# A change to a kernel

A Trainium2 kernel in raw Bass. Each change is traced through the code before it is run; then its result is given, and at the end why.

## The inputs

From the reference program:

~~~python
D_MODEL = 1024
BATCH = 1
SEQ = 256
DEPTH = 1
CHUNK = 64
Q_BLOCK = 128
EPS = 1e-6
FOX_HEADS = 4
FOX_DIM = 128
GDN_HEADS = 4
GDN_DK = 128
GDN_DV = 128
GDN_CONV = 4
SB_HEADS = 4
SB_DIM = 128
MEM_TOKENS = 256
MEM_HEADS = 4
MEM_DIM = 128
D_FF = 2816
FFN_CONV = 3
N_BRANCH = 3
FOX_W = FOX_HEADS * FOX_DIM
GDN_KW = GDN_HEADS * GDN_DK
GDN_VW = GDN_HEADS * GDN_DV
SB_W = SB_HEADS * SB_DIM
MEM_W = MEM_HEADS * MEM_DIM
IN_SPLITS = (
    FOX_W, FOX_W, FOX_W, FOX_HEADS,
    GDN_KW, GDN_KW, GDN_VW, GDN_HEADS, GDN_HEADS, GDN_VW,
    SB_W, SB_W, SB_W,
    N_BRANCH * D_MODEL,
)
N_IN = sum(IN_SPLITS)
RET_WIDTH = D_MODEL // 2
RET_HEADS = 4
RET_HEAD_DIM = RET_WIDTH // RET_HEADS
CONV_WIDTH = D_MODEL - RET_WIDTH
CONV_GROUPS = 8
CONV_K = 3
MIX_WIDTH = RET_WIDTH + CONV_WIDTH
IN_COLS = 4 * RET_WIDTH + 3 * CONV_WIDTH
CHUNK_2 = 128
ROPE_BASE = 10000.0
N_GROUPS = 8
EXPERTS_PER_GROUP = 8
N_EXPERTS = N_GROUPS * EXPERTS_PER_GROUP
TOP_K = 2
MOE_BLOCK = 128
def setup_inputs(seed=0):
    out = dict(first_inputs(seed))
    for name, value in second_inputs(seed + 1).items():
        if name != "x":
            out[name + "_2"] = value
    return out
def setup_inputs(seed=0):
    import zlib
    import numpy as np
    out = dict(_drawn_inputs(seed))
    spreads = {}
    factors = {'fox_qnorm': 5.192,
     'fox_knorm': 7.632,
     'gdn_onorm': 3.56,
     'gate_bias': 8.0,
     'norm_xq': 8.0,
     'norm_mem': 8.0,
     'mq_norm': 8.0,
     'mk_norm': 8.0,
     'ffn_conv_b': 4.565,
     'ret_gn_w_2': 5.577,
     'norm2_w_2': 3.207,
     'router_g_b_2': 8.0,
     'router_e_b_2': 8.0,
     'final_norm_w_2': 2.845}
    for name, (base, spread) in spreads.items():
        noise = np.random.default_rng([zlib.crc32(name.encode()), seed]).standard_normal(out[name].shape)
        drawn = base * np.exp(spread * noise) if base else spread * noise
        out[name] = __import__('jax').numpy.asarray(drawn.astype(out[name].dtype))
    for name, factor in factors.items():
        out[name] = (out[name] * factor).astype(out[name].dtype)
    return out
~~~

## The kernel

This version passes the check below. Parts that the changes do not touch are left out, as marked.

~~~python
from contextlib import ExitStack
import numpy as np
import concourse.bass as bass
from concourse import mybir
ALU = mybir.AluOpType
ACT = mybir.ActivationFunctionType
F32 = mybir.dt.float32
I32 = mybir.dt.int32
BF16 = mybir.dt.bfloat16
F32R = mybir.dt.float32r
AX = mybir.AxisListType.X
P = 128
T = 256
TT = T // P
D = 1024
DC = D // P
H = 4
CHUNK = 64
# ... lines 19 to 26 left out
SCALE = P ** -0.5
# ... lines 28 to 30 left out
UNIT = 2048
RAW = 5
HIGH = 3
def columns(*parts):
    at, n = {}, 0
    for name, width in parts:
        at[name] = slice(n, n + width)
        n += width
    return at, n
C1, NC1 = columns(("ident", P), ("ones", 256), ("inv1024", P), ("eps", 1), ("before", P), ("slots", CAP),
                  ("outranks", E), ("steps", MAXPASS - 1),
# ... lines 42 to 48 stand in the diff
                  ("conv2", 12), ("rows", 3))
# ... lines 50 to 55 stand in the diff
    UNITS += [f"U{_c}" for _c in (2 * _j + 2, 2 * _j + 3) if _c < FC] + [f"D{_j}"]
_d = UNITS.index("D0")
UNITS[_d:_d + 2] = ["U4", "D0"]
UNITS += [f"{_w}{_u}" for _w in ("q2", "k2", "v2", "gc2", "u2", "gb2", "g2", "o20", "o21") for _u in range(2)]
ORDER = {name: n for n, name in enumerate(UNITS)}
def program(nc, c1_in, c2_in, sm_in, rb_in, x_in, mem_in, dense_in, rows_w_in, router_w_in, final_w_in, experts_in, out):
    with ExitStack() as ctx:
        sems = {}
        def sem(name):
            if name not in sems:
                sems[name] = ctx.enter_context(nc.semaphore(name))
            return sems[name]
# ... lines 68 to 70 left out
        psum = ctx.enter_context(nc.psum_tensor("psum", [P, 8, 512], F32))
        warm_out = ctx.enter_context(nc.sbuf_tensor("warm_out", [P, 16], F32))
        last_pass_i = ctx.enter_context(nc.sbuf_tensor("last_pass_i", [P, 1], I32))
        def half(v, w=T):
            return v.rearrange("p (a b) -> p a b", b=w)
        def placed(name, at, shape, dtype=F32):
# ... lines 77 to 81 left out
        def carve(stage, at, *parts):
            tensors = {}
            for name, *shape in parts:
                tensors[name] = placed(f"{stage}_{name}", at, shape)
                at += int(np.prod(shape))
            return tensors, at
        A, FREE = carve("a", 0, ("gdn_qk", H, 2, T), ("gdn_v", H, T), ("kd", 2 * H, 2, P), ("k_in", 2 * H, P),
                        ("k_tail", 2 * H, P), ("eg", H, T))
        RING = FREE
        raw = carve("w", RING, ("raw", RAW, UNIT))[0]["raw"]
# ... lines 92 to 95 left out
        B, LATE = carve("all", RINGS_END, ("c1", C1_EARLY), ("sm", NSM), ("rb", 72), ("c1_late", NC1 - C1_EARLY),
                        ("x", DC, T), ("h", DC, T), ("h_lo", DC, T),
                        ("sq", DC, T))
        c1, c1_late, sm, rb, x, h, sq = (B[k] for k in ("c1", "c1_late", "sm", "rb", "x", "h", "sq"))
        H_AT = LATE - 3 * DC * T
        h_high, h_low = rounded("h_high", H_AT, DC, T), rounded("h_low", H_AT + DC * T, DC, T)
        AB, _ = carve("a", LATE, ("t", 2 * H, P), ("u", 2 * H, P), ("fox_q", H, T), ("fox_k", H, T), ("fox_v", TT, 512),
# ... lines 103 to 119 left out
        yb = rounded("yb_high", LATE + 9 * W4, H, T), rounded("yb_low", LATE + 8 * W4, H, T)
# ... lines 121 to 125 left out
        M, _ = carve("m", LATE, ("mem", DC, T), ("hm_hi", DC, T), ("hm_lo", DC, T), ("q", H, T), ("k", H, T), ("v", TT, 512),
# ... lines 127 to 131 left out
        F, _ = carve("f", LATE + DC * T, ("y", 3, 2, T), ("sa", 3, T), ("act", 2, T), ("act_hi", 4, T), ("act_lo", 4, T),
# ... lines 133 to 136 left out
        R, _ = carve("r", LATE, ("cat", DC, T), ("q", H, T), ("k", H, T), ("kraw", H, T), ("v", TT, 512), ("qraw", H, T),
# ... lines 138 to 142 left out
        R_G = LATE + DC * T + 6 * W4
        R_END = -(-_ // 8) * 8
        r_gained = rounded("r_gained_high", R_G, DC, T), rounded("r_gained_low", R_END, DC, T)
        X, X_END = carve("x", LATE, ("lg", TT, 72), ("one_g", TT, 8), ("el", TT, E), ("r", TT, 64),
                     ("gate", TT, E), ("member", TT, E), ("rank", TT, E), ("htok", TT, D), ("s", TT, GROUP * CAP),
                     ("sg", TT, GROUP * P), ("xt", DC, P), ("sil", P), ("act", P), ("actT", P), ("yb", T),
                     ("scat", T), ("count", 80))
        X["zero"] = placed("x_zero", X_END, (P,), BF16)
        X_END += P // 2
# ... lines 152 to 158 stand in the diff
            s = C1[name]
            n = s.stop - s.start if n is None else n
            at = s.start + lo
            return c1[base:base + rows, at:at + n] if at < C1_EARLY else c1_late[base:base + rows, at - C1_EARLY:at - C1_EARLY + n]
# ... lines 163 to 165 left out
        ident = C("ident")
        class Banks:
            def __init__(self, name, banks):
                self.banks, self.name, self.units = banks, name, {}
            def fill(self, pe, unit):
                n = len(self.units)
                self.units[unit] = n
                b, use = n % len(self.banks), n // len(self.banks)
                if use:
                    pe.wait_ge(sem(f"{self.name}_empty{b}"), use)
                return psum[:, self.banks[b], :]
            def filled(self, ins, unit):
                ins.then_inc(sem(f"{self.name}_full{self.units[unit] % len(self.banks)}"), 1)
# ... lines 179 to 189 left out
            def wait(self, eng, unit):
                n = self.units[unit]
                eng.wait_ge(*self.full(unit))
                return psum[:, self.banks[n % len(self.banks)], :]
            def release(self, eng, unit):
                eng.sem_inc(sem(f"{self.name}_empty{self.units[unit] % len(self.banks)}"), 1)
# ... lines 196 to 198 left out
        aux = Banks("aux", (4, 5, 6, 7))
# ... lines 200 to 250 left out
        def _(pe):
# ... lines 252 to 261 left out
            HI = (h_high, h_low)
# ... lines 263 to 270 left out
            def unit(name, src=HI, ready=None, order=range(DC), by_chunk=False, between=None):
                w, seen = parts(name, DC), [0]
                ps = half(proj.fill(pe, name))
                for k, i in [(k, i) for k in order for i in range(2)] if by_chunk else [(k, i) for i in range(2) for k in order]:
                    if between and (k, i) == (order[0], 1):
                        between()
                    chunk_ready(ready, k, seen)
                    last = product(ps[:, i, :], chunk_of(w, k, slice(i * P, (i + 1) * P)), chunk_of(src, k, slice(None)),
                                   k == order[0] and not (by_chunk and i), k == order[-1], skip_group_check=by_chunk)
                proj.filled(last, name)
                done[name] = proj.full(name)
            def unit_tok(name, src=HI, between=None):
                w = parts(name, DC)
                ps = half(proj.fill(pe, name))
                for t in range(TT):
                    for k in range(DC):
                        last = product(ps[:, t, :], chunk_of(src, k, slice(t * P, (t + 1) * P)), chunk_of(w, k, slice(None)),
                                       k == 0, k == DC - 1)
                    if t == 0 and between:
                        between()
                proj.filled(last, name)
                done[name] = proj.full(name)
# ... lines 293 to 492 left out
            def state_o(n):
                t, po = n // 2, CHUNK * (n % 2)
                ps = aux.fill(pe, f"o{n}")
                pe.wait_ge(sem("gdn_vnew"), n + 1)
                for hd in range(H if n else 0):
                    mm(ps[:, hd * CHUNK:(hd + 1) * CHUNK], A["state"][:, hd, :],
                       A["gdn_qk"][:, hd, 0, n * CHUNK:(n + 1) * CHUNK], start=(hd == 0), stop=False,
                       skip_group_check=True)
# ... lines 501 to 507 left out
            def state_d(n):
                t, po = n // 2, CHUNK * (n % 2)
                ps = aux.fill(pe, f"dS{n}")
                pe.wait_ge(sem("gdn_vnew"), n + 1)
                for hd in range(H):
                    un = t * H + hd
                    last = mm(ps[:, hd * P:(hd + 1) * P], A["k_tail"][po:po + CHUNK, un, :],
                              A["vnew"][po:po + CHUNK, hd * P:(hd + 1) * P], start=True, stop=True)
                aux.filled(last, f"dS{n}")
# ... lines 517 to 523 stand in the diff
                def middle():
                    for hd in (2 * (lv // 3), 2 * (lv // 3) + 1):
# ... lines 526 to 530 left out
            def gate(b, hf, p):
                unit(f"g{b}{hf}{p}")
            def o_unit(b, hf, p, src, ready):
                unit_o(f"o{b}", 2 * hf + p, src, ready)
            def branch(b, src, ready, steps):
                steps = iter(steps)
                def step():
                    f = next(steps, None)
                    if f:
# ... lines 540 to 547 stand in the diff
                        step()
            branch("a", ya, "ya", [
# ... lines 550 to 634 left out
            def down(j):
# ... lines 636 to 648 left out
                done[f"D{j}"] = aux.full("down3") if ends else (sem("ffn_act_used"), 2 * j + 2)
# ... lines 650 to 652 left out
            for c in range(4, FC, 2):
                if c + 2 < FC:
                    up(c + 2)
# ... lines 656 to 675 stand in the diff
                q, k = R["q"][:, hd, :], R["k"][:, hd, :]
                mm(ps[:, 0:T], k[:, 0:P], q, start=True, stop=True)
                aux.filled(mm(ps[:, T:384], k[:, P:T], q[:, P:T], start=True, stop=True), f"rs{hd}")
# ... lines 679 to 747 left out
            turn_h(0, 1, 2, 3)
# ... lines 749 to 759 stand in the diff
            keep_x(bank_of["htok00"], bank_of["htok10"])
# ... lines 761 to 766 left out
            def add_zeros(n):
                for z in range(n):
                    mm(psum[:, z % 4, 0:P], X["zero"][:, 0:P], X["zero"][:, 0:P], start=False, stop=False,
                       skip_group_check=True)
# ... lines 771 to 787 left out
            def gate_up(i, j, first=False):
                pe.wait_ge(sem(f"gu_loaded{j}"), 16 * GU_PIECES[j] if first else (i + LOADED_BY[j]) * 16)
                for k in range(DC):
# ... lines 791 to 793 left out
                        pe.wait_ge(sem("xt_lo_kept" if k < DC // 2 else "xt_hi_kept"), k // 2 % 2 + 1)
# ... lines 795 to 801 stand in the diff
                                  X["xt"][:, k, CAP * j:CAP * (j + 1)],
                                  expert_gu(j, k)[:, :, s * P:(s + 1) * P], start=(k == 0), stop=(k == DC - 1))
                    if first and j == 0 and k in (1, 3, 5):
                        last.then_inc(sem("gate_up"), 1)
                last.then_inc(sem("gate_up"), 1)
            def group_pass(i, first=False):
# ... lines 808 to 821 left out
                for j in range(GROUP):
# ... lines 823 to 827 left out
                    for t in range(TT):
                        last = nc.tensor.transpose(psum[:, 7, 256 + t * P:256 + (t + 1) * P],
                                                   X["sg"][:, t, j * P:(j + 1) * P], ident)
# ... lines 831 to 837 stand in the diff
                    if first or j >= 2:
                        pe.wait_ge(sem(f"dn_loaded{j}"), (i + DN_PIECES[j]) * 16)
                    for c in range(4):
                        if j == 3 and c == 2:
                            pe.wait_ge(sem("dn_loaded3_hi"), (i + 1) * 16)
                        for s in range(4):
                            last = mm(psum[32 * s:32 * s + 32, 7, 0:256], X["actT"][:, CAP * c:CAP * (c + 1)],
                                      expert_dn[j][:, c, s * T:(s + 1) * T], start=(c == 0), stop=(c == 3))
                        if first and j == 0 and c < 3:
# ... lines 847 to 856 stand in the diff
            with pe.Fori(1, last_pass + 1) as i:
                group_pass(i)
# ... lines 859 to 865 stand in the diff
            ac = nc.scalar.activation
            def link(ins):
                chain[0] += 1
                ins.then_inc(sem("act_chain"), 1)
                act.wait_ge(sem("act_chain"), chain[0])
# ... lines 871 to 875 left out
            def root(unit, out, n=T, scale=1.0):
# ... lines 877 to 880 left out
                act.sem_inc(sem("root_ready"), 1)
            def keep_sums(name):
                act.wait_ge(sem("group_sums"), NORMS.index(name) + 1)
                ps = psum[:, aux.banks[aux.units[f"ms_{name}"] % len(aux.banks)], :]
                ac(sq[:, 1, :], ps[:, 0:T], ACT.Copy).then_inc(sem("group_sums_kept"), 1)
            def mean_root(name):
# ... lines 887 to 890 left out
                act.sem_inc(sem("root_ready"), 1)
            def squares(name, src, ready, sq=sq):
                for q in range(DC // 2):
                    act.wait_ge(*ready(q))
                    ac(sq[:, 2 * q:2 * q + 2, :], src[:, 2 * q:2 * q + 2, :], ACT.Square).then_inc(sem("squares"), 1)
            def high_parts(name, src, dst):
                for q in range(DC // 2):
                    act.wait_ge(sem("normed"), chunks(name, 2 * q + 1))
                    ac(dst[:, 2 * q:2 * q + 2, :], src[:, 2 * q:2 * q + 2, :], ACT.Copy).then_inc(sem("input_high"), 1)
# ... lines 900 to 907 left out
            def ahead(name, n=HIGH):
                while w_next[0] <= min(ORDER[name] + n, LAST):
                    w = UNITS[w_next[0]]
                    act.wait_ge(*loaded(w))
                    if w_next[0] >= HIGH:
                        act.wait_ge(*done[UNITS[w_next[0] - HIGH]])
                    ac(high(w), raw[:, place(w), :], ACT.Copy).then_inc(sem("w_high"), 1)
                    w_next[0] += 1
# ... lines 916 to 933 left out
            squares("mix", x, lambda q: (sem(f"x_loaded{q // 2}"), 16))
# ... lines 935 to 1033 left out
            for t in range(TT):
                ps = aux.wait(act, f"turn_k{t}")
                for hd in range(H):
                    un = t * H + hd
                    ac(A["k_in"][:, un, :], ps[:, hd * P:(hd + 1) * P], ACT.Copy, scale=A["tok"][:, t, 12 + hd:13 + hd])
                    last = ac(A["k_tail"][:, un, :], ps[:, hd * P:(hd + 1) * P], ACT.Copy,
                              scale=A["tok"][:, t, 4 + hd:5 + hd])
# ... lines 1041 to 1049 left out
            def softmax_exp(buf, st, pre, hd, spans):
                act.wait_ge(sem(f"{pre}_max"), hd + 1)
                for t, (lo, n) in enumerate(spans):
                    last = ac(buf[:, hd % 2, lo:lo + n], buf[:, hd % 2, lo:lo + n], ACT.Exp,
                              bias=st[:, 8 * (hd % 2) + 2 + t:8 * (hd % 2) + 3 + t],
                              accum_out=st[:, 8 * (hd % 2) + 4 + t:8 * (hd % 2) + 5 + t])
                last.then_inc(sem(f"{pre}_exp"), 1)
            FSP = ((0, P), (P, T))
            def turned(name, hd, buf, n, done):
                ps = aux.wait(act, f"{name}{hd}")
                link(ac(buf[:, hd % 2, 0:n], ps[:, 0:n], ACT.Copy))
                aux.release(act, f"{name}{hd}")
# ... lines 1062 to 1068 stand in the diff
                if n >= 2:
                    act.wait_ge(sem("gate_used"), n - 1)
                for i in range(2):
                    br = "abc".index(b)
                    last = ac(A["gsb"][:, n % 2, i * T:(i + 1) * T], ps[:, i, :], ACT.Sigmoid,
                              bias=S_("gate_b", br * DC + hf * 4 + 2 * p + i))
                link(last)
                proj.release(act, f"g{b}{hf}{p}")
                act.sem_inc(sem("gate"), 1)
                ng[0] += 1
                ahead(f"g{b}{hf}{p}")
# ... lines 1080 to 1097 left out
            def sb_log(hd):
                ps = aux.wait(act, f"sz{hd}")
                if hd >= 2:
                    act.wait_ge(sem("yc"), hd - 1)
                w = A["pt"][:, hd % 2, :]
                if hd == 0:
                    act.wait_ge(sem("ya"), H)
                link(ac(w, ps[:, 0:384], ACT.Abs))
                link(ac(w, w, ACT.Exp, scale=-1.0))
                ac(w, w, ACT.Ln, bias=1.0).then_inc(sem("sb_ln"), 1)
            def sb_exp(hd):
                act.wait_ge(sem("sb_s"), hd + 1)
                ac(A["pt"][:, hd % 2, :], A["s"][:, hd % 2, :], ACT.Exp).then_inc(sem("sb_a"), 1)
            def o_evac(n):
# ... lines 1112 to 1119 stand in the diff
            for hd in range(H):
                ac(sq[:, hd, :], A["gdn_v"][:, hd, :], ACT.Square).then_inc(sem("head_squares"), 1)
# ... lines 1122 to 1200 left out
            def tap(c):
# ... lines 1202 to 1210 left out
                for g in range(2):
                    ch = g * FC + c
                    last = ac(F["y"][:, c % 3, g, :], ps[:, g, :], ACT.Identity, bias=S_("ffn_b", ch),
                              scale=S_("ffn_conv", 3 * ch + 2))
# ... lines 1215 to 1226 left out
            gained_high("n1", x, added(2), "norm1", r_gained[0])
            squares("n1", x, added(2))
# ... lines 1229 to 1237 stand in the diff
            mean_root("n1")
# ... lines 1239 to 1245 left out
            for u in range(2):
                ps = half(proj.wait(act, f"v2{u}"))
                for t in range(TT):
                    for hd in range(2 * u, 2 * u + 2):
                        n = TT * hd + t
                        last = ac(R["v"][:, t, hd * P:(hd + 1) * P], ps[:, t, (hd % 2) * P:(hd % 2 + 1) * P], ACT.Copy,
                                  accum_out=v_sums[:, n:n + 1])
# ... lines 1253 to 1275 left out
            for hd in range(H):
                ac(sq[:, hd, :], R["qraw"][:, hd, :], ACT.Square).then_inc(sem("head_squares"), 1)
# ... lines 1278 to 1310 left out
            def keep_htok(hf):
                for t in range(TT):
                    ps = proj.wait(act, f"htok{t}{hf}")
                    ac(X["htok"][:, t, hf * 512:(hf + 1) * 512], ps, ACT.Copy,
                       scale=X["count"][:, 22 + t:23 + t]).then_inc(sem("htok"), 1)
# ... lines 1316 to 1319 left out
            for t in range(TT):
                last = ac(X["r"][:, t, 8:16], X["lg"][:, t, 0:8], ACT.Exp, bias=X["r"][:, t, 1:2],
                          scale=X["count"][:, 22 + t:23 + t], accum_out=X["r"][:, t, 2:3])
            last.then_inc(sem("router_exp"), 1)
            act.wait_ge(sem("expert_max"), 1)
            for t in range(TT):
                last = ac(X["r"][:, t, 40:48], X["r"][:, t, 32:40], ACT.Exp, bias=X["r"][:, t, 4:5],
                          scale=X["count"][:, 22 + t:23 + t])
            last.then_inc(sem("router_exp"), 1)
            def keep_xt(q):
                nm = "xt_lo" if q < 2 else "xt_hi"
                act.wait_ge(sem(nm), q % 2 + 1)
                ac(X["xt"][:, 2 * q:2 * q + 2, :], half(psum[:, 4 + q % 2, 0:T], P),
                   ACT.Copy).then_inc(sem(f"{nm}_kept"), 1)
# ... lines 1334 to 1338 left out
            def group_pass(i, first=False):
                if not first:
                    act.wait_ge(sem("xt_lo"), i + 2)
                    ac(X["xt"][:, 0:4, :], half(psum[:, 4, :], P), ACT.Copy).then_inc(sem("xt_lo_kept"), 1)
                for j in range(GROUP):
                    q = i * GROUP + (j + 1)
                    act.wait_ge(sem("gate_up"), q + 3)
                    ac(X["sil"], psum[:, GU_BANK[j % 2], 0:P], ACT.Silu).then_inc(sem("e_silu"), 1)
                    act.wait_ge(sem("scatter"), q)
                    ac(X["scat"], psum[:, 7, 256:512], ACT.Copy).then_inc(sem("scatter_kept"), 1)
                    act.wait_ge(sem("e_turned"), q)
                    ac(X["actT"], psum[:, GU_BANK[j % 2], 256:384], ACT.Copy).then_inc(sem("e_actT"), 1)
            group_pass(0, True)
            act.wait_ge(sem("last_pass"), 1)
            last_pass = act.value_load(last_pass_i[0:1, 0:1], min_val=NG - 1, max_val=NG * MAXPASS - 1)
# ... lines 1354 to 1364 stand in the diff
            chain = [0]
            def link(ins):
                chain[0] += 1
                ins.then_inc(sem("dve_chain"), 1)
                dve.wait_ge(sem("dve_chain"), chain[0])
            roots = [0]
            def inverse_root(rs):
                roots[0] += 1
                dve.wait_ge(sem("root_ready"), roots[0])
                link(V.reciprocal(rs, rs))
# ... lines 1375 to 1411 left out
            def lows(name, n=0):
                while w_next[0] <= min(ORDER[name] + n, LAST):
                    w = UNITS[w_next[0]]
                    dve.wait_ge(sem("w_high"), pieces(w_next[0]))
                    V.tensor_tensor(low(w), raw[:, place(w), :], high(w).bitcast(F32),
                                    ALU.subtract).then_inc(sem("w_low"), 1)
                    w_next[0] += 1
# ... lines 1419 to 1446 left out
            def conv(nm, u):
# ... lines 1448 to 1450 left out
                for s in (1, 2, 3):
                    for i in range(2):
                        ch = 2 * n + i
                        o = conv_dst(ch)[:, s:T]
                        ins = V.scalar_tensor_tensor(o, ps[:, i, 0:T - s], S_("gdn_conv", 4 * ch + 3 - s), o,
# ... lines 1456 to 1606 left out
            for lv in range(len(LEVELS)):
                pair = (2 * (lv // 3), 2 * (lv // 3) + 1)
# ... lines 1609 to 1621 stand in the diff
                if lv == 1:
                    link(V.memset(A["full_u"], 0.0))
# ... lines 1624 to 1626 left out
            for t in range(TT):
# ... lines 1628 to 1635 stand in the diff
                for hd in range(H):
                    o, d = A["state"][:, hd, :], ps[:, hd * P:(hd + 1) * P]
                    if n == 0:
                        last = V.tensor_copy(o, d)
                    else:
                        last = V.scalar_tensor_tensor(o, o, A["eg"][:, hd, (n + 1) * CHUNK - 1:(n + 1) * CHUNK], d,
                                                      ALU.mult, ALU.add)
                link(last)
                aux.release(dve, f"dS{n}")
                dve.sem_inc(sem("gdn_state"), 1)
            def vnew(n):
                t, po = n // 2, CHUNK * (n % 2)
                ps = aux.wait(dve, f"wS{n}")
                link(V.tensor_tensor(half(A["vnew"][po:po + CHUNK, :], P), A["v_in"][po:po + CHUNK, t * H:(t + 1) * H, :],
                                     half(ps[po:po + CHUNK, :], P), ALU.add))
                aux.release(dve, f"wS{n}")
                dve.sem_inc(sem("gdn_vnew"), 1)
            def sb_keep(hd):
                ps = psum[:, 4 + aux.units[f"sz{hd}"] % 4, 0:384]
                s = A["s"][:, hd % 2, :]
                dve.wait_ge(sem("sb_ln"), hd + 1)
                link(V.scalar_tensor_tensor(s, ps, 0.0, A["pt"][:, hd % 2, :], ALU.max, ALU.add))
                V.tensor_tensor(s, s, C("sb_neg"), ALU.mult).then_inc(sem("sb_lk"), 1)
            def sb_masked(hd):
                dve.wait_ge(sem("sb_sum"), hd + 1)
                ps = psum[:, 4 + aux.units[f"sz{hd}"] % 4, 0:384]
                link(V.tensor_tensor(A["s"][:, hd % 2, :], ps, C("sb_mask"), ALU.add))
                aux.release(dve, f"sz{hd}")
                dve.sem_inc(sem("sb_s"), 1)
            ng = [0]
            def mix(b, hf, p):
                n = ng[0]
                u = 2 * hf + p
                ps = proj.wait(dve, f"o{b}{u}")
                dve.wait_ge(sem("gate"), n + 1)
                g = A["gsb"][:, n % 2, :]
                o = A["mixed"][:, 2 * u:2 * u + 2, :].rearrange("p a b -> p (a b)")
                if b == "a":
                    link(V.tensor_tensor(A["tmp2"][:, u, :], ps, g, ALU.mult))
                elif b == "c":
                    link(V.tensor_tensor(A["tmp"], ps, g, ALU.mult))
                    link(V.tensor_tensor(A["tmp2"][:, u, :], A["tmp2"][:, u, :], A["tmp"], ALU.add))
                else:
                    link(V.tensor_tensor(A["tmp"], ps, g, ALU.mult))
                    link(V.tensor_tensor(o, A["tmp2"][:, u, :], A["tmp"], ALU.add))
                    c = slice(2 * u, 2 * u + 2)
                    split(mixed[0][:, c, :], mixed[1][:, c, :], A["mixed"][:, c, :]).then_inc(sem("mixed"), 1)
                proj.release(dve, f"o{b}{u}")
# ... lines 1684 to 1691 stand in the diff
            mix("c", 0, 0); lows("gc11"); mix("c", 0, 1)
            inverse_heads(sq[:, 0, :])
            lows("oc_1")
            for hd in range(H):
# ... lines 1696 to 1702 left out
                split(yb[0][:, hd, :], yb[1][:, hd, :], o).then_inc(sem("yb"), 1)
# ... lines 1704 to 1820 left out
            for f in ("cosq", "sinq", "cosk", "sink"):
                V.tensor_tensor(R["c2"][:, C2[f]], R["c2"][:, C2[f]], sq[:, 0, :], ALU.mult).then_inc(sem("turns"), 1)
            lows("v20")
            dve.wait_ge(sem("turns"), 4)
            def rotary(nm):
# ... lines 1826 to 1837 stand in the diff
            rotary("k")
# ... lines 1839 to 2011 left out
            def group_pass(i, first=False):
                if not first:
                    dve.wait_ge(sem("xt_hi"), i + 2)
                    V.tensor_copy(X["xt"][:, 4:8, :], half(psum[:, 5, :], P)).then_inc(sem("xt_hi_kept"), 1)
                for j in range(GROUP):
                    q = i * GROUP + (j + 1)
                    dve.wait_ge(sem("e_silu"), q)
                    V.tensor_tensor(X["act"], X["sil"], psum[:, GU_BANK[j % 2], P:2 * P], ALU.mult).then_inc(sem("e_act"), 1)
                    dve.wait_ge(sem("down"), q + 3)
                    V.tensor_copy(X["yb"], psum[:, 7, 0:256]).then_inc(sem("e_y"), 1)
# ... lines 2022 to 2027 left out
            dve.wait_ge(sem("last_pass"), 1)
# ... lines 2029 to 2043 stand in the diff
                c = slice(hf * DC // 2, (hf + 1) * DC // 2)
                sp.dma_start(x[:, c, :], x_in[:, c, :]).then_inc(sem(f"x_loaded{hf}"), 16)
                c = slice(hf * UNIT // 2, (hf + 1) * UNIT // 2)
                sp.dma_start(raw[:, place(UNITS[0]), c], dense_in[0][:, c]).then_inc(
                    sem("first_half_loaded") if hf == 0 else loaded(UNITS[0])[0], 16)
# ... lines 2049 to 2056 left out
            for n, name in enumerate(UNITS):
# ... lines 2058 to 2064 left out
                if n >= RAW:
                    sp.wait_ge(*done[UNITS[n - RAW]])
# ... lines 2067 to 2072 left out
                if name == "U4":
                    sp.wait_ge(*added(0)(3))
                    sp.dma_start(R["c2"], c2_in).then_inc(sem("c2_loaded"), 16)
# ... lines 2076 to 2165 left out
                    load_part(e, at, n, E_W[f"all{j}"][:, at:at + n], landed)
# ... lines 2167 to 2173 stand in the diff
def constants():
    i = np.arange(P)
    c1 = np.zeros((P, NC1), np.float32)
    def put(c, at, name, v):
        c[:, at[name]] = v
# ... lines 2179 to 2191 left out
    same = i[:, None] // CHUNK == i[None, :] // CHUNK
    put(c1, C1, "chunk_mask", np.where(same & (i[None, :] >= i[:, None]), 0.0, NEG))
    lv = []
# ... lines 2195 to 2202 left out
    put(c1, C1, "outranks", np.where(n % 8 < n // 8, 0.0, np.finfo(np.float32).tiny)[None, :])
    put(c1, C1, "reset", (np.arange(T) % CHUNK != 0)[None, :])
    put(c1, C1, "steps", CAP * np.arange(1, MAXPASS)[None, :])
# ... lines 2206 to 2222 stand in the diff
        diag = np.where(rel >= 0, np.exp(lg * np.maximum(rel, 0)), 0.0)
        off = np.exp(lg * (rel + P))
        o = C2["decay"].start + hd * 384
        c2[:, o:o + 384] = np.concatenate([diag, off, diag], 1)
    return c1, c2
def kernel(**inputs):
# ... lines 2229 to 2236 left out
    c1, c2 = constants()
    sm = np.zeros((P, NSM), f32)
    def put(name, v):
        sm[:, SM[name]] = v
# ... lines 2241 to 2273 left out
        for hf in range(2):
            lay_all(f"g{b}{hf}", col["gate"][:, bn * D + hf * 512:bn * D + (hf + 1) * 512], 256)
        lay_all(f"o{b}_", a[f"w_o{b}"][0], 512)
    for hf in range(2):
# ... lines 2278 to 2316 left out
~~~

## The check

Each version is built for the chip and then run in the instruction-level simulator with its race detector on. The run must end, and the outputs must be finite and agree with the reference within bounds. A version can fail by a data race, a semaphore race, a deadlock, NaN or inf, wrong values, a read of memory that it has not written, or a refusal by the build. The simulator fills memory that was never written with NaN and refuses most reads of bytes that still belong to an earlier tile.

## Change 1, to the kernel above

~~~diff
--- before.py
+++ after.py
@@ -42,7 +42,7 @@
                   ("inv128", P), ("tri", P), ("fox_mask", 384), ("sb_neg", 384), ("sb_mask", 384), ("chunk_mask", P),
                   ("levels", P * len(LEVELS)), ("sel", H * 256), ("negsel", H * P), ("reset", T))
 C1_EARLY = C1["inv128"].start
-C2, NC2 = columns(("rot", P), ("cosq", T), ("sinq", T), ("cosk", T), ("sink", T), ("decay", H * 384))
+C2, NC2 = columns(("cosq", T), ("sinq", T), ("cosk", T), ("sink", T), ("decay", H * 384))
 SM, NSM = columns(("norm_mix", DC), ("norm_xq", DC), ("norm_mem", DC), ("norm_ffn", DC), ("norm1", DC),
                   ("norm2", DC), ("final", DC), ("fox_q", 1), ("fox_k", 1), ("gdn_o", 1), ("mq", 1), ("mk", 1),
                   ("ret_gn", H), ("gate_b", 3 * DC), ("gdn_conv", 48), ("ffn_conv", 6 * FC), ("ffn_b", 2 * FC),
@@ -50,6 +50,8 @@
 UNITS = [f"{_w}{_u}" for _w in ("gq", "gk", "gv", "gz", "fq", "fk", "fv", "sq", "sk", "sv") for _u in range(2)]
 for _b in "acb":
     UNITS += [f"g{_b}00", f"g{_b}01", f"o{_b}_0", f"g{_b}10", f"g{_b}11", f"o{_b}_1"]
+_d = UNITS.index("oa_0")
+UNITS[_d:_d + 2] = ["ga10", "oa_0"]
 UNITS += [f"{_w}{_u}" for _w in ("out0", "out1", "mk", "mq", "mv", "mo_") for _u in range(2)]
 UNITS += ["U0", "U1"]
 for _j in range(FC // 2):
@@ -152,7 +154,7 @@
         X["router_w"] = carve("x", X_END + 3 * SLOT, ("router_w", DC, 72))[0]["router_w"]
         sq_last = half(X["htok"][:, 0, 0:2 * T])
         tok_w = carve("y", 0, ("w", D))[0]["w"]
-        tok_sq = carve("y", H_AT + 2 * DC * T, ("sq", TT, 4, T))[0]["sq"]
+        tok_sq = carve("y", H_AT + 2 * DC * T, ("sq", TT, D))[0]["sq"]
         tok_out = carve("y", H_AT, ("out", TT, D))[0]["out"]
         tok_st = X["r"].rearrange("p a b -> p (a b)")
         def C(name, rows=P, lo=0, n=None, base=0):
@@ -517,7 +519,7 @@
             forget_pv = lambda hd: pv("fpv", hd, "fox_pT", A["pt"], A["fox_v"])
             solve_units = (lambda tu: unit("sk1", between=tu), lambda tu: unit_tok("sv0", between=tu),
                            lambda tu: unit_tok("sv1", between=tu), lambda tu: unit("ga00", between=tu),
-                           lambda tu: unit("ga01", between=tu), lambda tu: tu())
+                           lambda tu: unit("ga01", between=tu), lambda tu: unit("ga10", between=tu))
             forget = (fox_scores, fox_turn, forget_pv)
             for lv in range(len(LEVELS)):
                 solve_x(lv)
@@ -540,8 +542,10 @@
                         f()
                 for hf in range(2):
                     for p in range(2):
-                        if b != "a" or hf:
+                        if b != "a":
                             gate(b, hf, p)
+                        elif hf and not p:
+                            gate("a", 1, 1)
                         step()
                     for p in range(2):
                         o_unit(b, hf, p, src, ready)
@@ -656,20 +660,12 @@
                     up(c + 3)
                 down(c // 2)
             pe.wait_ge(sem("c2_loaded"), 32)
-            rot = R["c2"][:, C2["rot"]]
-            def rotate(nm):
-                for q in range(2):
-                    ps = half(aux.fill(pe, f"rot_{nm}{q}"))
-                    pe.wait_ge(sem("raw_qk"), 2 * (nm == "k") + q + 1)
-                    for i in range(2):
-                        last = mm(ps[:, i, :], rot, R[f"{nm}raw"][:, 2 * q + i, :], start=True, stop=True)
-                    aux.filled(last, f"rot_{nm}{q}")
             unit("q20", r_gained, gained_input("n1"), by_chunk=True)
             group_sums("n1")
             unit("q21", r_gained, between=lambda: total("n1"))
-            unit("k20", r_gained); rotate("q"); unit("k21", r_gained)
+            unit("k20", r_gained); unit("k21", r_gained)
             pe.wait_ge(sem("input_low"), quarter("n1", 3))
-            unit_tok("v20"); rotate("k"); unit_tok("v21")
+            unit_tok("v20"); unit_tok("v21")
             def ret_scores(hd):
                 ps = aux.fill(pe, f"rs{hd}")
                 pe.wait_ge(sem("ret_qk"), 2 + hd // 2 + 1)
@@ -749,11 +745,10 @@
             turn_h(4, 5, 6, 7)
             def keep_x(*banks):
                 for b in banks:
-                    for t in range(TT):
-                        for i in range(2):
-                            o = t * T + i * P
-                            last = mm(psum[:, b, o:o + P], x[:, 2 * b + i, t * P:(t + 1) * P], ident, start=(o == 0),
-                                      stop=False, is_transpose=True, skip_group_check=True)
+                    t, k0 = b // 2, 4 * (b % 2)
+                    for i in range(4):
+                        last = mm(psum[:, b, i * P:(i + 1) * P], x[:, k0 + i, t * P:(t + 1) * P], ident, start=(i == 0),
+                                  stop=False, is_transpose=True, skip_group_check=True)
                     last.then_inc(sem("x_kept"), 1)
             bank_of = {name: proj.banks[proj.units[name] % 4] for name in ("htok00", "htok10", "htok01", "htok11")}
             pe.wait_ge(sem("htok"), 2)
@@ -795,7 +790,8 @@
                     elif j == 0 and k == DC // 2:
                         pe.wait_ge(sem("xt_hi_kept"), i + 2)
                     if j == 3 and k == DC // 2:
-                        add_zeros(24)
+                        if first:
+                            add_zeros(24)
                         pe.wait_ge(sem("gu_loaded3_hi"), (i + 2) * 16)
                     for s in range(4):
                         last = mm(half(psum[32 * s:32 * s + 32, GU_BANK[j % 2], 0:256], P),
@@ -831,7 +827,7 @@
                     last.then_inc(sem("scatter"), 1)
                     pe.wait_ge(sem("e_act"), q)
                     nc.tensor.transpose(psum[:, GU_BANK[j % 2], 256:384], X["act"], ident).then_inc(sem("e_turned"), 1)
-                    if j == 3:
+                    if j == 3 and first:
                         add_zeros(16)
                     pe.wait_ge(sem("e_actT"), q)
                     pe.wait_ge(sem("scatter_kept"), q)
@@ -847,10 +843,10 @@
                             last.then_inc(sem("down"), 1)
                     last.then_inc(sem("down"), 1)
                     pe.wait_ge(sem("e_y"), q)
-                    for t in range(TT):
-                        for s in range(4):
-                            last = mm(psum[:, s, t * T:(t + 1) * T], X["scat"][32 * s:32 * s + 32, t * P:(t + 1) * P],
-                                      X["yb"][32 * s:32 * s + 32, :], start=False, stop=False, skip_group_check=True)
+                    for t, s in ((0, 0), (0, 2), (1, 1), (1, 3), (0, 1), (0, 3), (1, 0), (1, 2)):
+                        last = mm(psum[:, 2 * t + s // 2, s % 2 * T:(s % 2 + 1) * T],
+                                  X["scat"][32 * s:32 * s + 32, t * P:(t + 1) * P], X["yb"][32 * s:32 * s + 32, :],
+                                  start=False, stop=False, skip_group_check=True)
             group_pass(0, True)
             pe.wait_ge(sem("last_pass"), 1)
             last_pass = pe.value_load(last_pass_i[0:1, 0:1], min_val=NG - 1, max_val=NG * MAXPASS - 1)
@@ -859,7 +855,8 @@
             for b in range(4):
                 last = mm(psum[:, b, 0:2], X["zero"][:, 0:P], X["zero"][:, 0:2], start=False, stop=True,
                           skip_group_check=True)
-            last.then_inc(sem("moe_done"), 1)
+                if b % 2:
+                    last.then_inc(sem("moe_done"), 1)
         @block.scalar
         def _(act):
             chain = [0]
@@ -1062,7 +1059,7 @@
                 act.sem_inc(sem(done), 1)
             ng = [0]
             def gates(b, hf, p):
-                if hf and not p:
+                if hf and not p and b != "a":
                     ahead(f"o{b}_0")
                 ps = half(proj.wait(act, f"g{b}{hf}{p}"))
                 n = ng[0]
@@ -1112,8 +1109,9 @@
                 ps = aux.wait(act, f"o{n}")
                 link(ac(A["gdn_v"][:, :, n * CHUNK:(n + 1) * CHUNK], half(ps[:, 0:256], CHUNK), ACT.Copy))
                 aux.release(act, f"o{n}")
-            o_evac(0); sb_log(0); sb_log(1); sb_exp(0)
-            gates("a", 1, 0); o_evac(1); sb_exp(1); gates("a", 1, 1)
+            ahead("ga10")
+            o_evac(0); sb_log(0); sb_log(1); gates("a", 1, 0)
+            sb_exp(0); sb_exp(1); ahead("oa_0"); o_evac(1); gates("a", 1, 1)
             sb_log(2); sb_log(3); o_evac(2)
             gates("c", 0, 0); sb_exp(2); sb_exp(3); gates("c", 0, 1)
             o_evac(3)
@@ -1229,9 +1227,11 @@
             ahead(f"D{FC // 2 - 1}")
             def turn_raw(nm, u):
                 ps = proj.wait(act, f"{nm}2{u}")
-                link(ac(R[f"{nm}raw"][:, 2 * u:2 * u + 2, :], half(ps), ACT.Copy))
+                raw, turned = (R[k][:, 2 * u:2 * u + 2, :] for k in (f"{nm}raw", nm))
+                link(ac(raw, half(ps), ACT.Copy))
                 proj.release(act, f"{nm}2{u}")
-                act.sem_inc(sem("raw_qk"), 1)
+                act.dma_start(turned[0:P // 2], raw[P // 2:P]).then_inc(sem(f"turned_{nm}"), 16)
+                act.dma_start(turned[P // 2:P], raw[0:P // 2]).then_inc(sem(f"turned_{nm}"), 16)
             warm(ACT.Sqrt)
             turn_raw("q", 0)
             keep_sums("n1")
@@ -1354,11 +1354,15 @@
             with act.Fori(1, last_pass + 1) as i:
                 group_pass(i)
             warm(ACT.Sqrt)
-            act.wait_ge(sem("moe_done"), 1)
             for t in range(TT):
-                last = ac(tok_sq[:, t, :, :], psum[:, 0:4, t * T:(t + 1) * T], ACT.Square, accum_out=tok_st[:, t:t + 1])
-            link(last)
-            ac(tok_st[:, 2:4], tok_st[:, 0:2], ACT.Sqrt, scale=1.0 / D, bias=C("eps")).then_inc(sem("root_ready"), 1)
+                act.wait_ge(sem("moe_done"), t + 1)
+                if t:
+                    act.wait_ge(sem("result"), 1)
+                link(ac(tok_sq[:, t, :], psum[:, 2 * t:2 * t + 2, :], ACT.Square, accum_out=tok_st[:, t:t + 1]))
+                ac(tok_st[:, 2 + t:3 + t], tok_st[:, t:t + 1], ACT.Sqrt, scale=1.0 / D, bias=C("eps")).then_inc(
+                    sem("root_ready"), 1)
+            act.wait_ge(sem("tok_factor"), 1)
+            ac(tok_out[:, 1, 512:], tok_out[:, 1, 512:], ACT.Copy, scale=tok_st[:, 3:4]).then_inc(sem("result_act"), 1)
         @block.vector
         def _(dve):
             V = nc.vector
@@ -1609,13 +1613,15 @@
                 if lv + 1 < len(LEVELS):
                     dve.wait_ge(*aux.full(f"x{lv}1"))
                     lm(lv + 1)
+                if lv == 5:
+                    lows("oa_0")
                 for hd in pair:
                     if lv % 3 == 0:
                         fmax(hd)
                     elif lv % 3 == 2:
                         fout(hd)
                 if 0 < lv < 5:
-                    lows(("sv1", "ga00", "ga01", "oa_0")[lv - 1])
+                    lows(("sv1", "ga00", "ga01", "ga10")[lv - 1])
                 for nm in ("t", "u"):
                     for c in range(2 if nm == "u" or lv < len(LEVELS) - 1 else 0):
                         solve_sub(lv, c, nm)
@@ -1628,8 +1634,9 @@
                 ps = aux.wait(dve, f"sol_u{t}")
                 link(V.tensor_copy(A["v_in"][:, t * H:(t + 1) * H, :], half(ps, P)))
                 aux.release(dve, f"sol_u{t}")
-            V.tensor_copy(A["vnew"][0:CHUNK, :].rearrange("p (a b) -> p a b", b=P),
-                          A["v_in"][0:CHUNK, 0:H, :]).then_inc(sem("gdn_vnew"), 1)
+                if t == 0:
+                    V.tensor_copy(A["vnew"][0:CHUNK, :].rearrange("p (a b) -> p a b", b=P),
+                                  A["v_in"][0:CHUNK, 0:H, :]).then_inc(sem("gdn_vnew"), 1)
             dve.wait_ge(sem("gdn_w"), 2)
             def state(n):
                 ps = aux.wait(dve, f"dS{n}")
@@ -1684,8 +1691,8 @@
                 dve.sem_inc(sem("gate_used"), 1)
                 ng[0] += 1
             sbout = lambda hd: head_out("spv", hd, yc, "yc")
-            state(0); sb_keep(0); lows("ga10"); lows("ga11"); sb_keep(1); mix("a", 0, 0); vnew(1); mix("a", 0, 1); sb_masked(0)
-            sb_masked(1); lows("oa_1"); state(1); sbout(0); mix("a", 1, 0); lows("gc00"); sbout(1); vnew(2); mix("a", 1, 1)
+            state(0); sb_keep(0); lows("ga11"); mix("a", 0, 0); sb_keep(1); vnew(1); mix("a", 0, 1); sb_masked(0)
+            lows("oa_1"); sb_masked(1); state(1); sbout(0); mix("a", 1, 0); lows("gc00"); sbout(1); vnew(2); mix("a", 1, 1)
             lows("gc01")
             sb_keep(2); sb_keep(3); state(2); sb_masked(2); sb_masked(3); vnew(3); lows("oc_0"); sbout(2); sbout(3)
             lows("gc10")
@@ -1826,12 +1833,11 @@
                 cos, sin = (R["c2"][:, C2[f"{f}{nm}"]].rearrange("p (a b) -> p a b", a=1).broadcast_to([P, 2, T])
                             for f in ("cos", "sin"))
                 for q in range(2):
-                    ps = half(aux.wait(dve, f"rot_{nm}{q}"))
+                    dve.wait_ge(sem(f"turned_{nm}"), 64)
                     raw, o = R[f"{nm}raw"][:, 2 * q:2 * q + 2, :], R[nm][:, 2 * q:2 * q + 2, :]
-                    V.tensor_tensor(o, ps, sin, ALU.mult)
+                    V.tensor_tensor(o, o, sin, ALU.mult)
                     link(V.tensor_tensor(raw, raw, cos, ALU.mult))
                     link(V.tensor_tensor(o, o, raw, ALU.add))
-                    aux.release(dve, f"rot_{nm}{q}")
                     dve.sem_inc(sem("ret_qk"), 1)
             rotary("q")
             lows("gc20")
@@ -2029,15 +2035,22 @@
             last_pass = dve.value_load(last_pass_i[0:1, 0:1], min_val=NG - 1, max_val=NG * MAXPASS - 1)
             with dve.Fori(1, last_pass + 1) as i:
                 group_pass(i)
-            dve.wait_ge(sem("moe_done"), 1)
+            dve.wait_ge(sem("moe_done"), 2)
             dve.wait_ge(sem("final_w_loaded"), 16)
-            inverse_root(tok_st[:, 2:4])
-            for t in range(TT):
-                for hf in range(2):
-                    c = slice(hf * 512, (hf + 1) * 512)
-                    V.scalar_tensor_tensor(half(tok_out[:, t, c]), psum[:, 2 * hf:2 * hf + 2, t * T:(t + 1) * T],
-                                           tok_st[:, 2 + t:3 + t], half(tok_w[:, c]), ALU.mult, ALU.mult).then_inc(
-                                               sem("result"), 1)
+            for hf in range(2):
+                c = slice(hf * 512, (hf + 1) * 512)
+                last = V.tensor_tensor(tok_out[:, 1, c], psum[:, 2 + hf, :], tok_w[:, c], ALU.mult)
+            last.then_inc(sem("result"), 1)
+            inverse_root(tok_st[:, 2:3])
+            for hf in range(2):
+                c = slice(hf * 512, (hf + 1) * 512)
+                V.scalar_tensor_tensor(tok_out[:, 0, c], psum[:, hf, :], tok_st[:, 2:3], tok_w[:, c], ALU.mult,
+                                       ALU.mult).then_inc(sem("result"), 1)
+            dve.wait_ge(sem("result"), 1)
+            inverse_root(tok_st[:, 3:4])
+            dve.sem_inc(sem("tok_factor"), 1)
+            V.tensor_scalar(tok_out[:, 1, 0:512], tok_out[:, 1, 0:512], tok_st[:, 3:4], None, ALU.mult).then_inc(
+                sem("result"), 1)
         @block.sync
         def _(sp):
             for hf in range(2):
@@ -2167,7 +2180,7 @@
             sp.wait_ge(sem("gate_up"), last_pass * GROUP + (GROUP + 3))
             sp.dma_start(tok_w, final_w_in).then_inc(sem("final_w_loaded"), 16)
             for q in range(4):
-                sp.wait_ge(sem("result"), q + 1)
+                sp.wait_ge(*((sem("result"), q + 2) if q < 3 else (sem("result_act"), 1)))
                 o = (slice(None), q // 2, slice(q % 2 * 512, (q % 2 + 1) * 512))
                 sp.dma_start(out[o], tok_out[o]).then_inc(sem("stored"), 16)
             sp.wait_ge(sem("stored"), 64)
@@ -2206,17 +2219,14 @@
     put(c1, C1, "eps", EPS)
     c2 = np.zeros((P, NC2), np.float32)
     hf = P // 2
-    rot = np.zeros((P, P))
-    rot[i[:hf] + hf, i[:hf]] = -1.0
-    rot[i[:hf], i[:hf] + hf] = 1.0
-    put(c2, C2, "rot", rot)
+    sign = np.where(i < hf, -1.0, 1.0)[:, None]
     inv = (np.float32(10000.0) ** (-np.arange(hf, dtype=np.float32) / np.float32(hf))).astype(np.float32)
     ang = (np.arange(T, dtype=np.float32)[None, :] * inv[:, None]).astype(np.float32)
     cos, sin = np.tile(np.cos(ang), (2, 1)), np.tile(np.sin(ang), (2, 1))
     put(c2, C2, "cosq", cos * SCALE)
-    put(c2, C2, "sinq", sin * SCALE)
+    put(c2, C2, "sinq", sign * sin * SCALE)
     put(c2, C2, "cosk", cos)
-    put(c2, C2, "sink", sin)
+    put(c2, C2, "sink", sign * sin)
     for hd in range(H):
         lg = np.log1p(-(2.0 ** (-5.0 - hd)))
         rel = (i[None, :] - i[:, None]).astype(np.float64)
~~~

### Trace

1. Hunks in diff order.
- `C2` loses "rot", so `NC2` drops 128 columns.
- `UNITS` swaps "oa_0" and "ga10".
- `tok_sq` becomes `(TT, D)`, still 2048 words.
- PE: `ga10` moves into solve level 5, and `branch("a")` issues only `ga11`.
- PE: `rotate` goes, which removes four aux units and the `raw_qk` waits.
- PE: `keep_x` and the scatter change to a token-major layout of banks 0-3; the `add_zeros` calls in `gate_up` and `group_pass` run only when `first`; `moe_done` is raised twice.
- ACT: gates are reordered; `turn_raw` issues DMAs into R["q"]/R["k"] on `turned_q`/`turned_k`; the final norm runs per t.
- DVE: `lows` are reordered; the first `vnew` copy is earlier; `rotary` works on DMA data; the tail is rewritten with `tok_factor`.
- SP: store waits change.
- Host: a sign is folded into `sinq`/`sink`.

2. Weight order. With g = index of ga00: ga00 g, ga01 g+1, ga10 g+2, oa_0 g+3, ga11 g+4, oa_1 g+5, gc00 g+6. PE consumes ga00, ga01, ga10 at levels 3, 4, 5, then oa0/oa1, then ga11, then oa2/oa3. That is the list order, so `done[UNITS[n - RAW]]` and `done[UNITS[w_next[0] - HIGH]]` stay monotone.

3. Is ga10's low part ready at PE level 5? DVE does `lows(("sv1", "ga00", "ga01", "ga10")[lv - 1])` at lv 4. It needs `w_high` for g+2, the same index as the old "oa_0" there. The conversion waits for done[g-1] = sv1, which PE finished at level 2. Closed.

4. DVE at lv 5 now runs `lows("oa_0")`, index g+3, before that level's `solve_sub`. ACT converts g+3 in `gates("a",0,0)` through `ahead("ga00")`, which waits for done[ga00] from PE level 3. Could ACT place that gate after work needing DVE level 5? The calls for a00 and a01 are in left-out lines, so no cycle can be shown. This is a residual deadlock risk.

5. ACT after the solve: `ahead("ga10")` reaches g+5 = oa_1 after ga10 is full. Then `o_evac(0); sb_log(0); sb_log(1); gates("a", 1, 0)`. That gate has n=2 and waits for `gate_used` 1, from `mix("a",0,0)`. DVE gets there by state(0), sb_keep(0) (sb_ln 1), lows("ga11") (g+4, converted in gates a01), then oa0. oa0 needs the already split oa_0. `sb_exp(0)` no longer blocks the gate. sb_keep(1) now follows oa0; a PE `sb_sum` for head 1 ahead of oa0 would close a cycle, but the step list is left out. `sb_masked` stood after mix a01 already, which fits sums issued later. `ahead("oa_0")` waits for oa1 and reaches g+6; gates a11 then needs ga11. No cycle appears in the printed lines.

6. proj banks: number sk1 0, sv0 1, sv1 2, ga00 3, ga01 4, ga10 5, oa0 6, oa1 7, ga11 8, oa2 9, oa3 10. ga11 needs ga01 released by ACT; oa2 needs ga10, released by gates a10; oa3 needs oa0, released by mix a00. All come earlier.

7. `vnew` copy at t == 0: it reads v_in units 0..3, written by the linked copy just before. It does not touch t=1 units. Closed.

8. Rotation values. Old `rot[i+64, i] = -1`, `rot[i, i+64] = 1`: output i<64 is -raw[i+64], output i+64 is raw[i]. New: `turned[0:P // 2]` takes raw[64:128] and sine carries -1 for i<64; the other half +1. Equal.

9. Rotation ordering. `link(ac(raw, ...))` waits for the copy before each `act.dma_start`. Four DMAs share `turned_q`: 4 x 16 = 64. The DVE waits for 64, the complete sum, so no intermediate completion count can satisfy it; the Trainium skill warns that a partial count proves nothing. After that wait both DMA reads of raw are over, so `V.tensor_tensor(raw, raw, cos, ...)` is safe.

10. Old readers of R["q"]/R["k"]: bytes from LATE+2048 overlap F["y"] and F["sa"]. These now receive DMA before DVE's old first write. `turn_raw` follows PE q20, which follows the n1 input, which follows `added(2)` on x, which follows the last down product made from those buffers. Ordered through the data chain. ACT reaches `turn_raw("q",1)` without waiting for rotary; k21 precedes v20 on PE, so waiting for all 64 creates no visible loop.

11. Removed waits: the four rot fills are a multiple of four aux slots, so later aux banks are unchanged. `pe.wait_ge(sem("c2_loaded"), 32)` stays before `total("n1")`, and through the root it still precedes DVE's use of c2. Closed.

12. Token-major sums. `keep_x`: bank b takes t=b//2, chunks 4(b%2)..+3. Scatter column s*256 of tile t goes to bank 2t+s//2, column (s%2)*256. Same element map; `start=(i == 0)` clears each bank once. The fp32 transposes set its bits.

13. Row tiles now share a bank: bank 0 gets s=0, later s=1. The skill says TensorE row tiles must not write one bank at once. Order: (0,0),(0,2),(1,1),(1,3),(0,1),(0,3),(1,0),(1,2). (0,1) uses row tile 1 and so follows (1,1) there; (0,0) was issued before (1,1), and matmuls complete in program order. Likewise (0,3) follows (1,3) on row tile 3. (1,0) and (1,2) start after those. So same-bank writes are separated. Removing `add_zeros` removes only zero sums.

14. Final norm. `moe_done` 1 comes from bank 1's matmul, 2 from bank 3's. ACT t=0 reads banks 0,1 while PE may still write 2,3. DVE waits for 2 and reads banks 2,3, then raises `result` 1; ACT t=1 waits for that before reading 2,3. DVE reads 0,1 only after `root_ready`, raised after ACT's linked square. No bank conflict.

15. Counts: `result` 1 = tile 1 products, 2 and 3 = tile 0 halves, 4 = tile 1 low half. SP waits for 2, 3, 4, then `result_act` 1: matching outputs. `tok_factor` follows the linked reciprocal; ACT scales 512:, DVE 0:512, disjoint.

16. Operand legality: `ac(tok_sq[:, t, :], psum[:, 2 * t:2 * t + 2, :], ...)` has output [128,1024] against input [128,2,512]. Counts agree at 1024 per partition, but shapes differ, while other printed calls match them with `half`. The Trainium skill does not say that the builder wants equal shapes. The encoding carries separate patterns, so the values are right if it builds. This stays a build risk.

17. Weighing: no printed line shows a failure. The remaining risks are the shape mismatch in step 16 and the unseen gate and step positions in steps 4 and 5. The riskiest new access, DMA into R["q"], is closed by `dve.wait_ge(sem(f"turned_{nm}"), 64)`. The forecast is a pass.

Verdict before the run: it passes the check (chance of passing: 72 in 100).

### Result

The version failed with a data race.

~~~text
PsumBankConflict: PSUM bank conflict (core 0): PE WRITE(psum) and the earlier PE WRITE(psum) both use PSUM bank 0, partitions 0-31, and nothing orders them: the earlier instruction is PE instruction #5700 and engine PE is only synchronized with PE instructions through #5699. PSUM collision: two Tensor Engine matmuls from different row tiles (stationary operands at SBUF partitions 0 and 32, tiling mode 32x128) write the same PSUM bank quadrant (partitions 0-127 and 0-127) without ordering. The PE array runs different row tiles of one tiling mode concurrently; on trn2 this is NRT error 1004 (PSUM_COLLISION) at 4 or more fp32 columns per matmul and silently wrong sums at 1-2 columns.
Prior Instruction I-6524 :  PE Matmult wait:S[e_y]>=1 out=[dt.float32@psum_set:[[4096, 128], [1, 256]]] in=[dt.float32@x_yb_161_set:[[256, 32], [1, 256]], dt.float32@x_scat_162_set:[[256, 32], [1, 128]]] start_tensor_calc=False stop_tensor_calc=False tile_size=(32, 128) tile_position=(0, 0) 
Current Instruction I-6528 :  PE Matmult out=[dt.float32@psum_set+256:[[4096, 128], [1, 256]]] in=[dt.float32@x_yb_161_set+8192:[[256, 32], [1, 256]], dt.float32@x_scat_162_set+8192:[[256, 32], [1, 128]]] start_tensor_calc=False stop_tensor_calc=False tile_size=(32, 128) tile_position=(32, 0) 
~~~

## Trying a fix

The message names two scatter matmuls of the first expert, after `e_y` 1: (0, 0) writes bank 0 from row tile 0, and (0, 1) writes it from row tile 32. The earlier one is PE #5700, while PE is synchronized only through #5699. Before, bank `s` belonged to row tile `s`; the new `psum[:, 2 * t + s // 2, ...]` gives every bank two row tiles, with three matmuls between them but no wait. A repair can make PE wait until the first four, on four different banks, have completed. One semaphore on (1, 3), waited for before (0, 1), serves all four banks, since matmuls complete in order, and keeps the token-major layout. The build has no semaphore to spare, so `tok_factor` gives up its own and becomes one more count of `result`.

~~~diff
--- before.py
+++ after.py
@@ -845,4 +845,7 @@
                     pe.wait_ge(sem("e_y"), q)
                     for t, s in ((0, 0), (0, 2), (1, 1), (1, 3), (0, 1), (0, 3), (1, 0), (1, 2)):
+                        if (t, s) == (0, 1):
+                            last.then_inc(sem("row_tiles"), 1)
+                            pe.wait_ge(sem("row_tiles"), q)
                         last = mm(psum[:, 2 * t + s // 2, s % 2 * T:(s % 2 + 1) * T],
                                   X["scat"][32 * s:32 * s + 32, t * P:(t + 1) * P], X["yb"][32 * s:32 * s + 32, :],
@@ -1362,5 +1365,5 @@
                 ac(tok_st[:, 2 + t:3 + t], tok_st[:, t:t + 1], ACT.Sqrt, scale=1.0 / D, bias=C("eps")).then_inc(
                     sem("root_ready"), 1)
-            act.wait_ge(sem("tok_factor"), 1)
+            act.wait_ge(sem("result"), 4)
             ac(tok_out[:, 1, 512:], tok_out[:, 1, 512:], ACT.Copy, scale=tok_st[:, 3:4]).then_inc(sem("result_act"), 1)
         @block.vector
@@ -2049,5 +2052,5 @@
             dve.wait_ge(sem("result"), 1)
             inverse_root(tok_st[:, 3:4])
-            dve.sem_inc(sem("tok_factor"), 1)
+            dve.sem_inc(sem("result"), 1)
             V.tensor_scalar(tok_out[:, 1, 0:512], tok_out[:, 1, 0:512], tok_st[:, 3:4], None, ALU.mult).then_inc(
                 sem("result"), 1)
@@ -2181,5 +2184,5 @@
             sp.dma_start(tok_w, final_w_in).then_inc(sem("final_w_loaded"), 16)
             for q in range(4):
-                sp.wait_ge(*((sem("result"), q + 2) if q < 3 else (sem("result_act"), 1)))
+                sp.wait_ge(*((sem("result"), (2, 3, 5)[q]) if q < 3 else (sem("result_act"), 1)))
                 o = (slice(None), q // 2, slice(q % 2 * 512, (q % 2 + 1) * 512))
                 sp.dma_start(out[o], tok_out[o]).then_inc(sem("stored"), 16)
~~~

Each expert raises `row_tiles` once and waits for `q`, as it does for `e_y`, so the counts agree in the loop too. The next expert's scatter waits for `e_y`, which follows its `down` matmuls. `result` now counts products 1, tile 0 halves 2 and 3, factor 4, last half 5, all raised in order by one engine, and each waiter has its own count. The semaphore total stays the same. What remains is a fault hidden in the rewritten final norm. Chance of passing: 86 in 100.

The patched version passed the check.

The pass confirms that the wait on `row_tiles` orders the two row tiles in each of the four banks, and that the new counts of `result` hold; the patched version was not run on a chip. It cures the fault and keeps the token-major layout. It gives up the overlap of the two halves of each scatter. That no semaphore was to spare rests on left-out lines, and folding `tok_factor` into `result` was not tested alone. Not every waiter on `result` has its own count, as the try says: ACT and DVE both wait for 1, which is safe because each waits for at least that count.

## Why change 1 failed

The deciding rule is on the Trainium skill's PSUM page: different row tiles may not access one bank at the same time, and software has to synchronize them; disjoint columns do not help. Before the change, `psum[:, s, t * T:(t + 1) * T]` kept each row tile in its own bank. For the spaced order without a wait, the chip's behaviour remains unclear: matmuls are measured to start and end in program order, but that order was not run there.

The trace in hindsight. Step 13 went wrong: "So same-bank writes are separated." It found the right pairs and cited the row-tile rule, then let program order and the intervening (1,1) and (1,3) stand in for synchronization. The printed loop has one `pe.wait_ge(sem("e_y"), q)` before all eight matmuls and none inside, which shows the gap. The old `psum[:, s, ...]` should have stood out as a protection that the change took away.

Step 17 was false where it said "no printed line shows a failure": the scatter loop is printed. It then named the DMA into R["q"] as the riskiest access, which ranked the wrong one. Step 16's build risk did not come true: the build accepted the shapes. The deadlock feared in steps 4 and 5 did not occur either. The patched version keeps the rotation of steps 8 to 11, the token-major map of step 12 and the bank order of step 14, and it passed with them.

To carry over. When a change re-maps the outputs of row-tiled matmuls, list the row tile and PSUM bank of each one. Where two row tiles of one tiling mode write one bank and quadrant, their writes need a wait or an explicit drain between them; spacing them in the PE queue does not satisfy the check.
